# A change to a kernel

A Trainium2 kernel in raw Bass. Each change is traced through the code before it is run; then its result is given, and at the end why.

## The inputs

From the reference program:

~~~python
D_MODEL = 1024
BATCH = 1
SEQ = 256
DEPTH = 2
HEAD_DIM = 64
SWEEP_BLOCK = 128
RMS_EPS = 1e-6
NEG_INF = -1e30
MLA_HEADS = 8
MLA_Q_RANK = 256
MLA_KV_RANK = 128
MLA_NOPE = 64
MLA_ROPE = 32
MLA_V = 64
ROPE_THETA = 10000.0
SWA_HEADS = 8
SWA_KV_HEADS = 2
SWA_WINDOW = 128
MOBA_HEADS = 8
MOBA_BLOCK = 256
MOBA_TOPK = 3
SB_HEADS = 8
REL_BUCKETS = 32
REL_MAX_DIST = 2048
REL_HEADS = 8
N_GROUPS = 4
EXPERTS_PER_GROUP = 8
N_EXPERTS = N_GROUPS * EXPERTS_PER_GROUP
EXPERT_TOPK = 2
D_EXPERT = 256
MOE_CHUNK = 128
N_EVEN = (DEPTH + 1) // 2
N_ODD = DEPTH // 2
SWA_Q_W = SWA_HEADS * HEAD_DIM
SWA_KV_W = SWA_KV_HEADS * HEAD_DIM
IN_EVEN = MLA_Q_RANK + MLA_KV_RANK + MLA_ROPE + SWA_Q_W + 2 * SWA_KV_W
SPLIT_EVEN = (MLA_Q_RANK, MLA_Q_RANK + MLA_KV_RANK, MLA_Q_RANK + MLA_KV_RANK + MLA_ROPE,
              MLA_Q_RANK + MLA_KV_RANK + MLA_ROPE + SWA_Q_W,
              MLA_Q_RANK + MLA_KV_RANK + MLA_ROPE + SWA_Q_W + SWA_KV_W)
_drawn_inputs = setup_inputs
def setup_inputs(seed: int = 0) -> dict:
    key = jax.random.key(seed)
    k = jax.random.split(key, 21)
    f32 = jnp.float32
    nrm = lambda kk, shape, fan_in: jax.random.normal(kk, shape, f32) * fan_in ** -0.5
    gain = lambda kk, shape: 1.0 + 0.05 * jax.random.normal(kk, shape, f32)
    return {
        "x": jax.random.normal(k[0], (BATCH, SEQ, D_MODEL), f32),
        "norm_mix": gain(k[1], (DEPTH, D_MODEL)),
        "norm_ffn": gain(k[2], (DEPTH, D_MODEL)),
        "norm_final": gain(k[3], (D_MODEL,)),
        "rel_bias_table": 0.3 * jax.random.normal(k[4], (REL_BUCKETS, REL_HEADS), f32),
        "w_in_even": nrm(k[5], (N_EVEN, D_MODEL, IN_EVEN), D_MODEL),
        "g_mla_q": gain(k[6], (N_EVEN, MLA_Q_RANK)),
        "g_mla_kv": gain(k[7], (N_EVEN, MLA_KV_RANK)),
        "w_mla_qb": nrm(k[8], (N_EVEN, MLA_Q_RANK, MLA_HEADS * (MLA_NOPE + MLA_ROPE)), MLA_Q_RANK),
        "w_mla_kvb": nrm(k[9], (N_EVEN, MLA_KV_RANK, MLA_HEADS * (MLA_NOPE + MLA_V)), MLA_KV_RANK),
        "swa_sinks": 0.5 * jax.random.normal(k[10], (N_EVEN, SWA_HEADS), f32),
        "w_out_even": nrm(k[11], (N_EVEN, MIX_EVEN, D_MODEL), MIX_EVEN),
        "w_in_odd": nrm(k[12], (N_ODD, D_MODEL, IN_ODD), D_MODEL),
        "w_out_odd": nrm(k[13], (N_ODD, MIX_ODD, D_MODEL), MIX_ODD),
        "moe_w_group": nrm(k[14], (DEPTH, D_MODEL, N_GROUPS), D_MODEL),
        "moe_b_group": 0.01 * jax.random.normal(k[15], (DEPTH, N_GROUPS), f32),
        "moe_w_router": nrm(k[16], (DEPTH, D_MODEL, N_EXPERTS), D_MODEL),
        "moe_b_router": 0.01 * jax.random.normal(k[17], (DEPTH, N_EXPERTS), f32),
        "moe_w_gate": nrm(k[18], (DEPTH, N_EXPERTS, D_MODEL, D_EXPERT), D_MODEL),
        "moe_w_up": nrm(k[19], (DEPTH, N_EXPERTS, D_MODEL, D_EXPERT), D_MODEL),
        "moe_w_down": nrm(k[20], (DEPTH, N_EXPERTS, D_EXPERT, D_MODEL), D_EXPERT),
    }
def setup_inputs(seed=0):
    import zlib
    import numpy as np
    out = dict(_drawn_inputs(seed))
    spreads = {}
    factors = {'moe_b_group': 8.0, 'moe_b_router': 2.816}
    for name, (base, spread) in spreads.items():
        noise = np.random.default_rng([zlib.crc32(name.encode()), seed]).standard_normal(out[name].shape)
        drawn = base * np.exp(spread * noise) if base else spread * noise
        out[name] = __import__('jax').numpy.asarray(drawn.astype(out[name].dtype))
    for name, factor in factors.items():
        out[name] = (out[name] * factor).astype(out[name].dtype)
    return out
~~~

## The kernel

This version passes the check below. Parts that the changes do not touch are left out, as marked.

~~~python
from contextlib import ExitStack
import numpy as np
import concourse.bass as bass
from concourse import mybir
F32 = mybir.dt.float32
I32 = mybir.dt.int32
ALU = mybir.AluOpType
ACT = mybir.ActivationFunctionType
AX = mybir.AxisListType
P = 128
T = 256
TT = T // P
D = 1024
KD = D // P
HALF = D // 2
HEADS = 8
HD = 64
DEPTH = 2
EPS = 1e-6
NEG = -1e30
MLA_QR, MLA_KVR, ROPE = 256, 128, 32
MLA_SCALE = float(HD + ROPE) ** -0.5
HEAD_SCALE = float(HD) ** -0.5
WINDOW = 128
BUCKETS, MAX_DIST = 32, 2048
GROUPS, PER_GROUP = 4, 8
EXPERTS = GROUPS * PER_GROUP
NR = GROUPS + EXPERTS
FE = 256
SLOTS = 32
LOT = P // SLOTS
LOTS = EXPERTS // LOT
ROUNDS = T // SLOTS
BUILDS = LOTS + 1
RING = 6
SLOT_COLS = KD * HALF
BLK = T + P
def shape_constants():
# ... lines 39 to 54 left out
    one = np.ones((HD, T), np.float32)
# ... lines 56 to 89 left out
class Banks:
# ... lines 91 to 106 left out
    def read(self, eng, key):
        b, n = self.at[key]
        eng.wait_ge(self.full[b], n + 1)
        return self.t[b]
    def taken(self, eng, key):
        b, n = self.at[key]
        eng.wait_ge(self.free[b], n + 1)
    def release(self, ins, key):
        ins.then_inc(self.free[self.at[key][0]], 1)
class Steps:
    def __init__(self, sem):
        self.sem, self.n = sem, 0
    def __call__(self, eng, ins):
        self.n += 1
        ins.then_inc(self.sem, 1)
        eng.wait_ge(self.sem, self.n)
def trunk(nc, x, stream, kvb, router_w, params, table, consts, onehot, masks, w_gate, w_up, w_down, out, at):
    ctx = ExitStack()
    with ctx:
        def sb(name, shape, dt=F32):
            return ctx.enter_context(nc.sbuf_tensor(name, shape, dt))
        sems = {}
        def sem(name):
            if name not in sems:
                sems[name] = ctx.enter_context(nc.semaphore(name))
            return sems[name]
        B = Banks(nc, ctx)
        bank = B.t
        bias_rows = nc.dram_tensor("bias_rows", [2, HEADS, P * (BLK + 1)], F32, kind="Internal").ap()
        ring = sb("ring", [P, RING, SLOT_COLS])
        con = sb("con", [P, consts.shape[1]])
        par = sb("par", [P, PAR_COLS])
        rw = sb("rw", [P, DEPTH, KD, GROUPS + EXPERTS])
        tab = sb("tab", [BUCKETS, HEADS])
        hot = sb("hot", [BUCKETS, BLK])
        msk = sb("msk", [HEADS, 2, BLK])
        rows = sb("rows", [HEADS, 2, BLK])
# ... lines 144 to 151 stand in the diff
        v2 = sb("v2", [P, TT, 512])
        bias = sb("bias", [P, HEADS, BLK])
        sc = sb("sc", [P, 3, BLK])
        pr = sb("pr", [P, 3, BLK])
        cs = sb("cs", [P, 2, BLK])
        pt = sb("pt", [P, 2, BLK])
        nm = sb("nm", [P, 3, 10])
        nsink = sb("nsink", [P, HEADS])
        st = sb("st", [P, 16])
        lg = sb("lg", [P, TT, GROUPS + EXPERTS])
        mem = sb("mem", [P, TT, EXPERTS])
        nrounds = sb("nrounds", [P, 1], I32)
        rank = sb("rank", [P, TT, 2])
        base = sb("base", [P, TT, 2])
        gate = sb("gate", [P, TT, 2])
        cur = sb("cur", [P, TT, 2])
        sil = sb("sil", [P, 2, P])
        hT = sb("hT", [P, 2, P])
        def view(tile, a, shape):
            flat = tile[:, :, :].rearrange("p a b -> p (a b)")[:, a:a + int(np.prod(shape))]
# ... lines 172 to 178 stand in the diff
        rt = view(v1, 0, [16, TT, EXPERTS])
        sel = view(v2, 0, [TT, P])
        wsel = view(v2, TT * P, [TT * 2, P])
        wT = view(v2, 3 * TT * P, [T])
        xg = view(bias, 0, [KD, P])
        part = view(bias, D, [2, 512])
        ys = view(bias, 2 * D, [2, HALF])
        after = view(cs, 0, [BLK + 1])
        def c(name, rows_=slice(0, P)):
            return con[rows_, at[name][0]:at[name][1]]
        def pcol(name, k=None):
# ... lines 190 to 195 stand in the diff
        upto = []
        for l in range(DEPTH):
# ... lines 198 to 225 left out
            B.plan(("route parts", l), 1)
# ... lines 227 to 240 stand in the diff
                self.wsel_built = sem(f"{name}_wsel_built")
                self.sel_step = sem(f"{name}_sel_step")
                self.gathered = sem(f"{name}_gathered")
                self.x_ready = sem(f"{name}_x_ready")
                self.w_turned = sem(f"{name}_w_turned")
                self.w_ready = sem(f"{name}_w_ready")
                self.part_ready = sem(f"{name}_part_ready")
                self.summed = sem(f"{name}_summed")
                self.silu_ready = sem(f"{name}_silu_ready")
                self.h_ready = sem(f"{name}_h_ready")
                self.y_done = sem(f"{name}_y_done")
                self.y0_ready = sem(f"{name}_y0_ready")
# ... lines 253 to 263 stand in the diff
            if i == 0:
                eng.wait_ge(sem("x_loaded"), 16 * TT)
            elif i % 2:
# ... lines 267 to 276 stand in the diff
            return l == 1 and n >= HEADS
        def swa_head(n):
            return (n - HEADS) // 2 + 4 * (n % 2)
        def in1_reads(eng, e, which):
            dst = ([qT[:, 2 * i:2 * i + 2, :] for i in (0, 1)] + [kT[:, 2 * i:2 * i + 2, :] for i in (0, 1)]
                   + [v1[:, i, :] for i in range(TT)]
                   + [qT[:, 4 + 2 * i:6 + 2 * i, :] for i in (0, 1)] + [kT[:, 4 + 2 * i:6 + 2 * i, :] for i in (0, 1)]
                   + [v2[:, i, :] for i in range(TT)])
            for i in range(12):
                if i % 2 == which:
                    src = B.read(eng, ("in1", i))
# ... lines 288 to 290 left out
                        ins = e.activation(o, s, ACT.Copy)
# ... lines 292 to 300 stand in the diff
            act.wait_ge(q.summed, it * LOT + LOT)
            nc.scalar.activation(sil[:, :, :], bank[2][:, 0:2 * P].rearrange("p (j s) -> p j s", j=2),
                                 ACT.Silu).then_inc(q.silu_ready, 1)
            act.wait_ge(q.y_done, it + 1)
            nc.scalar.activation(ys[:, 0, :], bank[4][:, :], ACT.Copy).then_inc(q.y0_ready, 1)
        def route(dve, V, l, step):
            NG = GROUPS
            def wide(a, n):
                return a.unsqueeze(2).broadcast_to([P, TT, n])
# ... lines 310 to 314 left out
            ins = V.tensor_tensor(lg[:, :, :], src[:, 0:TT * HD].rearrange("p (t n) -> p t n", t=TT)[:, :, 0:NR],
                                  rb, ALU.add)
            B.release(ins, ("route", l))
            B.taken(dve, ("route", l))
            G, E = lg[:, :, 0:NG], lg[:, :, NG:]
            best = rt[:, 0, :, 0:8]
# ... lines 321 to 327 stand in the diff
                                                 in1=order, op0=ALU.is_equal, op1=ALU.mult)
                step(dve, ins)
                step(dve, V.tensor_reduce(col(1), tmp, AX.X, ALU.max))
                step(dve, V.tensor_tensor(mark, tmp, wide(col(1), n_), ALU.is_equal))
            first_max(G, 0, c("first4"), NG, rt[:, 2, :, 0:NG], rt[:, 3, :, 0:NG])
            step(dve, V.tensor_scalar(rt[:, 2, :, 0:NG], rt[:, 3, :, 0:NG], 1.0, -NEG, ALU.subtract, ALU.mult))
            step(dve, V.tensor_tensor(rt[:, 4, :, :].rearrange("p t (g e) -> p t g e", g=NG),
                                      E.rearrange("p t (g e) -> p t g e", g=NG),
                                      rt[:, 2, :, 0:NG].unsqueeze(3).broadcast_to([P, TT, NG, PER_GROUP]), ALU.add))
            step(dve, V.tensor_reduce(col(2), rt[:, 4, :, :], AX.X, ALU.max))
            first_max(rt[:, 4, :, :], 2, c("first32"), EXPERTS, rt[:, 5, :, :], rt[:, 6, :, :])
            step(dve, V.scalar_tensor_tensor(out=rt[:, 4, :, :], in0=rt[:, 6, :, :], scalar=3.0 * NEG,
                                             in1=rt[:, 4, :, :], op0=ALU.mult, op1=ALU.add))
# ... lines 341 to 347 stand in the diff
                                                 ALU.mult, ALU.add, dst[:, tt, i:i + 1])
                return ins
# ... lines 350 to 358 stand in the diff
            step(dve, V.tensor_tensor(gate[:, :, 1], gate[:, :, 0], st[:, 12:14], ALU.mult))
            src = B.read(dve, ("rank", l))
            for i in range(2):
                marked(rank, i, lambda tt: src[:, tt * EXPERTS:(tt + 1) * EXPERTS])
            ins = V.tensor_reduce(st[:, 14:15], src[:, TT * EXPERTS:(TT + 1) * EXPERTS], AX.X, ALU.max)
            B.release(ins, ("rank", l))
            B.taken(dve, ("rank", l))
# ... lines 366 to 372 stand in the diff
            ins = V.tensor_tensor(pos, base[:, :, :], rank[:, :, :], ALU.add)
            if later:
                yield V.tensor_scalar(under, rank[:, :, :], 0.0, AWAY, ALU.is_lt, ALU.mult)
                yield V.tensor_tensor(over, over, under, ALU.add)
            else:
                yield ins
            yield V.tensor_tensor(cur[:, :, :], pos, over, ALU.add)
# ... lines 380 to 382 left out
        def next_round(dve, V, l, r):
            s = sem(f"round_step{l}")
            n = (r - 1) * (PLACING + 1)
            V.tensor_scalar(rank[:, :, :], rank[:, :, :], float(SLOTS), None, ALU.subtract).then_inc(s, 1)
# ... lines 387 to 390 left out
        def pick(dve, V, q, n):
# ... lines 392 to 405 left out
            V.tensor_scalar(cur[:, :, :], cur[:, :, :], float(P), None, ALU.subtract).then_inc(q.sel_step, 1)
            dve.wait_ge(q.sel_step, n * 2 + 2)
            V.memset(st[:, 9:10], 0.0)
        def dve_lot(dve, V, q, it, n):
            l = q.l
            gain = par[:, PAR[f"gffn{l}"][0]:PAR[f"gffn{l}"][1]]
            for hf in range(2):
                dve.wait_ge(q.gathered, it * 2 + (hf + 1))
# ... lines 414 to 416 left out
            dve.wait_ge(q.w_turned, it + 1)
            V.tensor_copy(wT[:, :], bank[4][:, 0:T]).then_inc(q.w_ready, 1)
            pick(dve, V, q, n)
            dve.wait_ge(q.silu_ready, it + 1)
            V.tensor_tensor(hT[:, :, :], sil[:, :, :], bank[2][:, 2 * P:4 * P].rearrange("p (j s) -> p j s", j=2),
                            ALU.mult).then_inc(q.h_ready, 1)
            dve.wait_ge(q.freed[RING - 1], q.free_base[RING - 1] + 1 + it)
            V.tensor_copy(ys[:, 1, :], bank[5][:, :]).then_inc(q.y1_ready, 1)
            for hf in range(2):
                for tt in range(TT):
                    dve.wait_ge(q.combined, it * 4 + (2 * hf + tt + 1))
                    dst = h[:, tt, hf * HALF:(hf + 1) * HALF]
                    V.tensor_tensor(dst, dst, bank[6 + tt][:, :], ALU.add).then_inc(q.added, 1)
# ... lines 430 to 436 stand in the diff
            for hf in range(2):
                for k in range(4):
                    for tt in range(TT):
                        src = u[:, tt, :].rearrange("p (d k) -> p k d", k=KD)[:, 4 * hf + k, :]
# ... lines 441 to 448 left out
            def total(e):
                pe.wait_ge(q.part_ready, it * LOT + (e + 1))
                for j in range(4):
                    ins = mm(bank[2][:, j * P + e * SLOTS:j * P + (e + 1) * SLOTS],
# ... lines 453 to 469 stand in the diff
                    total(e - 1)
            total(LOT - 1)
            pe.wait_ge(q.h_ready, it + 1)
            pe.wait_ge(q.w_ready, it + 1)
            for pair in range(LOT // 2):
                s = LOT + pair
                pe.wait_ge(q.landed[s], q.land_base[s] + (it + 1) * 32)
                w = ring[:, s, :].rearrange("p (e j n) -> p e j n", e=2, j=2)
                for hf in range(2):
# ... lines 479 to 482 left out
                    if hf == 1:
                        ins.then_inc(q.freed[s], 1)
                    elif pair == 1:
                        ins.then_inc(q.y_done, 1)
            for hf in range(2):
                pe.wait_ge((q.y0_ready, q.y1_ready)[hf], it + 1)
                for tt in range(TT):
                    if hf:
                        pe.wait_ge(q.added, it * 4 + (tt + 1))
                    mm(bank[6 + tt][:, :], wT[:, tt * P:(tt + 1) * P], ys[:, hf, :], True, True)\
                        .then_inc(q.combined, 1)
# ... lines 494 to 506 stand in the diff
                    sp.wait_ge(q.freed[s], q.free_base[s] + it)
                    half = ring[:, s, :].rearrange("p (e j n) -> p e j n", e=2, j=2)
                    for e in range(2):
# ... lines 510 to 528 stand in the diff
                sp.dma_start(h[:, tt, :], x[0, tt * P:(tt + 1) * P, :]).then_inc(sem("x_loaded"), 16)
            sp.dma_start(par[:, 0:PAR_COLS - D], params[:, 0:PAR_COLS - D]).then_inc(sem("par_loaded"), 16)
            sp.dma_start(con[:, 0:P], consts[:, 0:P]).then_inc(sem("ident_loaded"), 16)
            half = SLOT_COLS // 2
            sp.dma_start(ring[:, 0, 0:half], stream[0, :, 0:half]).then_inc(sem("slot0_half_landed"), 16)
            sp.dma_start(ring[:, 0, half:], stream[0, :, half:]).then_inc(sem("slot0_landed"), 16)
            sp.dma_start(con[:, P:], consts[:, P:]).then_inc(sem("con_loaded"), 16)
            for s in (1, 2):
                sp.dma_start(ring[:, s, :], stream[s]).then_inc(sem(f"slot{s}_landed"), 16)
                if s == 1:
                    sp.dma_start(ring[:, 3, 0:1024], kvb).then_inc(sem("slot3_landed"), 16)
# ... lines 540 to 560 stand in the diff
                sp.dma_start(out[0, tt * P:(tt + 1) * P, :], u[:, tt, :]).then_inc(sem("stored"), 16)
            sp.wait_ge(sem("stored"), 16 * TT)
        @block.gpsimd
        def _(pool):
# ... lines 565 to 575 left out
                    pool.dma_start(bias[:, :, a:a + n], src_ap).then_inc(sem("bias_ready"), 16)
            spread(0)
            pool.wait_ge(sem("kr_parts"), 1)
# ... lines 579 to 585 stand in the diff
            step = Steps(sem("act_step"))
# ... lines 587 to 590 left out
            def norm_half(i):
                act.wait_ge(sem("eps_ready"), 1)
                nc.scalar.activation(st[:, 6:7], st[:, 8:9], ACT.Sqrt)
                h_complete(act, i)
                act.wait_ge(sem("h_read"), i)
                nc.scalar.activation(junk[:, :], h[:, 0, :], ACT.Square,
                                     accum_out=st[:, 0:1]).then_inc(sem("ss_act"), 1)
                act.wait_ge(sem("ss_act"), i + 1)
                act.wait_ge(sem("ss_dve"), i + 1)
                nc.scalar.activation(st[:, 2:4], st[:, 0:2], ACT.Sqrt, bias=st[:, 8:9],
                                     scale=1.0 / D).then_inc(sem("std_ready"), 1)
# ... lines 602 to 613 left out
            for l in range(DEPTH):
# ... lines 615 to 619 left out
                if l == 0:
# ... lines 621 to 631 left out
                    for i in range(4):
                        src = B.read(act, ("mk", i))
                        for j in range(2):
                            ins = nc.scalar.activation(kT[0:HD, 2 * i + j, :], src[HD * j:HD * (j + 1), 0:T], ACT.Copy)
# ... lines 636 to 638 left out
                for i in range(2 * HEADS + 2):
# ... lines 640 to 646 stand in the diff
                                                 accum_out=nm[:, j, 2:3])
                            ins = nc.scalar.activation(pr[:, j, T:BLK], sc[:, j, T:BLK], ACT.Exp,
                                                       bias=nm[:, j, 1:2], accum_out=nm[:, j, 3:4])
                            if l == 0 and i >= HEADS:
# ... lines 651 to 657 stand in the diff
                            nc.scalar.activation(pr[:, j, :], sc[:, j, :], ACT.Sigmoid, scale=-1.0)\
                              .then_inc(sem("left_ready"), 1)
                            nc.scalar.activation(sc[:, j, :], sc[:, j, :], ACT.Sigmoid)\
                              .then_inc(sem("share_ready"), 1)
                    if i >= 2:
                        n = i - 2
                        src = B.read(act, ("t", l, n))
# ... lines 665 to 670 left out
                uT_banks(l, "ffn")
# ... lines 672 to 690 stand in the diff
        @block.vector
        def _(dve):
            step = Steps(sem("dve_step"))
            V = nc.vector
            step(dve, V.memset(st[:, 8:9], EPS))
            V.memset(st[:, 9:10], 0.0).then_inc(sem("eps_ready"), 1)
# ... lines 697 to 707 left out
            def roots(i):
                h_complete(dve, i)
                V.tensor_tensor_reduce(u[:, 1, :], h[:, 1, :], h[:, 1, :], 1.0, 0.0, ALU.mult, ALU.add,
                                       st[:, 1:2]).then_inc(sem("ss_dve"), 1)
                dve.wait_ge(sem("std_ready"), i + 1)
                V.reciprocal(st[:, 4:6], st[:, 2:4]).then_inc(sem("rstd_ready"), 1)
                dve.wait_ge(sem("rstd_ready"), i + 1)
                dve.wait_ge(sem("ss_dve"), i + 1)
            def norm_turn(i, l, which):
                roots(i)
                V.tensor_scalar(u[:, 1, :], h[:, 1, :], st[:, 5:6], None, ALU.mult).then_inc(sem("u1_ready"), 1)
# ... lines 719 to 730 left out
            for l in range(DEPTH):
                norm_turn(2 * l, l, "mix")
                if l == 0:
# ... lines 734 to 763 left out
                    for i in range(4):
                        src = B.read(dve, ("mq", i))
                        ins = V.tensor_tensor(qT[:, 2 * i:2 * i + 2, :], src[:, :].rearrange("p (c t) -> p c t", c=2),
# ... lines 767 to 770 left out
                for i in range(2 * HEADS + 6):
                    if i < 2 * HEADS:
# ... lines 773 to 779 stand in the diff
                            scale, add = HEAD_SCALE, bias[:, swa_head(i), :]
                            dve.wait_ge(sem("bias_ready"), 32)
                        elif i < HEADS:
                            scale, add = HEAD_SCALE, bias[:, i, :]
                            dve.wait_ge(sem("bias_ready"), 64)
                        else:
                            scale, add = HEAD_SCALE, c("strict")
                        if is_sb(l, i):
                            ins = V.scalar_tensor_tensor(out=sc[:, j, :], in0=src[:, 0:BLK], scalar=scale, in1=add,
                                                         op0=ALU.mult, op1=ALU.add)
                            B.release(ins, ("s", l, i))
                        else:
                            for seg, (c0, c1) in enumerate(((0, T), (T, BLK))):
                                ins = V.tensor_tensor_reduce(sc[:, j, c0:c1], src[:, c0:c1], add[:, c0:c1], scale,
                                                             -3e38, ALU.add, ALU.max, nm[:, j, 8 + seg:9 + seg])
                            B.release(ins, ("s", l, i))
                            B.taken(dve, ("s", l, i))
# ... lines 797 to 803 stand in the diff
                        if n == HEADS:
# ... lines 805 to 811 left out
                        V.tensor_tensor(pr[:, j, :], sc[:, j, :], after[:, 1:BLK + 1], ALU.mult)\
# ... lines 813 to 825 stand in the diff
                        ins = V.tensor_copy(oT[:, n // 2, :], src[:, 0:T])
                        B.release(ins, ("o", l, n // 2))
                for i in range(4):
                    src = B.read(dve, ("out", l, i))
                    tt, hf = i // 2, i % 2
                    dst = h[:, tt, hf * HALF:(hf + 1) * HALF]
                    ins = V.tensor_tensor(dst, dst, src[:, :], ALU.add)
# ... lines 833 to 836 left out
                pick(dve, V, main[l], BUILDS * l)
# ... lines 838 to 844 stand in the diff
                        next_round(dve, V, l, r)
                        pick(dve, V, more[l], (r - 1) * BUILDS)
# ... lines 847 to 856 stand in the diff
                V.scalar_tensor_tensor(out=u[:, tt, :], in0=h[:, tt, :], scalar=st[:, 4 + tt:5 + tt],
# ... lines 858 to 860 left out
        def _(pe):
            spent = []
            def carry(ins):
                if spent:
                    ins.then_inc(sem(f"slot{spent.pop()}_freed"), 1)
# ... lines 866 to 898 left out
            for l in range(DEPTH):
# ... lines 900 to 960 left out
                else:
                    n = 0
                    for s in range(RING):
                        arrived(pe, ("in", 1), s)
                        w = win(s)
                        for i in range(2):
# ... lines 967 to 969 left out
                            else:
                                for j in range(2):
                                    ins = featured(o[:, j * T:(j + 1) * T], w, (2 * i + j) * P, P,
                                                   first=l if n == 0 and j == 0 else None)
# ... lines 974 to 1001 left out
                for i in range(2 * HEADS + 3):
# ... lines 1003 to 1005 left out
                    if 0 <= n < 2 * HEADS:
# ... lines 1007 to 1013 stand in the diff
                        nc.tensor.transpose(o[:, P:2 * P], w[:, 0:P], ident)
# ... lines 1015 to 1017 left out
                    if n >= 0:
# ... lines 1019 to 1021 left out
                        mm(o[p0:p0 + HD, 0:T], values(n, 0), pt[:, n % 2, 0:T], True, True)
# ... lines 1023 to 1029 stand in the diff
                    tt, hf = i // 2, i % 2
                    s = LOT + hf
# ... lines 1032 to 1034 left out
                    for k in range(KD):
# ... lines 1036 to 1063 left out
                ins = mm(o[:, 2 * EXPERTS:3 * EXPERTS], ones, mem[:, 1, :], False, True)
                B.written(ins, ("rank", l))
# ... lines 1066 to 1085 stand in the diff
    w0 = inp["w_in_even"][0]
    kr = MLA_QR + MLA_KVR
    half = ROPE // 2
    a, b = (kr, kr + half), (kr + half, kr + ROPE)
# ... lines 1090 to 1139 left out
~~~

## The check

Each version is built for the chip and then run in the instruction-level simulator with its race detector on. The run must end, and the outputs must be finite and agree with the reference within bounds. A version can fail by a data race, a semaphore race, a deadlock, NaN or inf, wrong values, a read of memory that it has not written, or a refusal by the build. The simulator fills memory that was never written with NaN and refuses most reads of bytes that still belong to an earlier tile. The race detector takes semaphore waits and drains, with what follows from them, as order. Queue order serves between TensorE's matmuls and transposes, except in the row-tile case below; on another engine it does not order a compute instruction's write after an earlier compute instruction's read, whatever the distance. It also counts as data races, when nothing orders them, two engines on one PSUM bank and 32-partition quadrant, reads included; two matmuls from different row tiles of one tiling mode into one bank and quadrant; and two Pool instructions in which different Q7 cores both read or both write the same 16 partitions, the cores being counted from each operand's start partition. A wait on an engine's compute instruction covers its earlier compute instructions. Most reads of SBUF or PSUM bytes last written under another tensor's name are refused, padding included.

## Change 1, to the kernel above

~~~diff
--- before.py
+++ after.py
@@ -144,8 +144,8 @@
         h = sb("h", [P, TT, D])
         u = sb("u", [P, TT, D])
         uT = sb("uT", [P, KD, T])
-        qT = sb("qT", [P, HEADS, T])
-        kT = sb("kT", [P, HEADS, T])
+        qk = sb("qk", [P, 2 * HEADS, T])
+        qT, kT = qk[:, 0:HEADS, :], qk[:, HEADS:, :]
         swq = sb("swq", [P, 4, T])
         swk = sb("swk", [P, T])
         v1 = sb("v1", [P, TT, 512])
@@ -172,7 +172,7 @@
             names = " ".join("abc"[:len(shape)])
             sizes = dict(zip("abc"[1:], shape[1:]))
             return flat.rearrange(f"p ({names}) -> p {names}", **sizes) if len(shape) > 1 else flat
-        junk = view(kT, 0, [D])
+        junk = view(sc, 0, [D])
         oT = view(u, 0, [KD, T])
         low, lowsq = sc[:, :, 0:T], pr[:, :, 0:T]
         lowr, krt = cs[:, :, 0:T], pt[:, :, 0:T]
@@ -190,6 +190,8 @@
             a, b = PAR[name]
             return par[:, a:b] if k is None else par[:, a + k:a + k + 1]
         ident, ones = c("ident"), c("ones")
+        def gate_up(e, odd):
+            return view(qk, 0, [SLOT_COLS]) if odd and e == 0 else ring[:, e, :]
         def win(s):
             return ring[:, s, :].rearrange("p (k n) -> p k n", k=KD)
         B.plan("rows", 7)
@@ -227,14 +229,17 @@
             B.plan(("route", l), 0)
             B.plan(("rank", l), 2)
             upto.append(list(B.uses))
-        moe1 = [2 + LOTS] * 4 + [3 + LOTS] * 2
-        moe0 = [1] * RING
-        land = {("in", 0): [0] * RING, ("moe", 0): [16] * RING,
-                ("in", 1): [16 + 32 * LOTS] * RING, ("out", 1): [32 + 32 * LOTS] * RING,
-                ("moe", 1): [32 + 32 * LOTS] * 4 + [48 + 32 * LOTS] * 2}
+        runs = [LOTS // 2] + [LOTS] * (RING - 1) + [LOTS // 2]
+        moe0 = [1] * RING + [0]
+        moe1 = [moe0[s] + runs[s] + (1, 1, 1, 1, 2, 2, 0)[s] for s in range(RING + 1)]
+        land = {("in", 0): [0] * RING, ("moe", 0): [16] * RING + [0],
+                ("in", 1): [16 + 32 * n for n in runs[:RING]], ("out", 1): [32 + 32 * n for n in runs[:RING]]}
+        land[("moe", 1)] = [land[("in", 1)][s] + (16, 16, 16, 16, 32, 32)[s] for s in range(RING)] + [32 * runs[RING]]
         def arrived(eng, phase, s):
             eng.wait_ge(sem(f"slot{s}_landed"), land[phase][s] + 16)
         class Set:
+            def use(self, e, odd, it, it2):
+                return (RING if odd else 0, it2) if e == 0 else (e, it)
             def __init__(self, name, l, ring_base, land_base, own):
                 self.name, self.l, self.free_base, self.land_base = name, l, ring_base, land_base
                 self.sel_built = sem(f"{name}_sel_built")
@@ -253,11 +258,11 @@
                 self.y1_ready = sem(f"{name}_y1_ready")
                 self.combined = sem(f"{name}_combined")
                 self.added = sem(f"{name}_added")
-                self.landed = [sem(f"{'more' + str(l) + '_' if own else ''}slot{s}_landed") for s in range(RING)]
-                self.freed = [sem(f"{'more' + str(l) + '_' if own else ''}slot{s}_freed") for s in range(RING)]
-        main = [Set("moe", l, [n - LOTS * l for n in (moe0, moe1)[l]],
-                    [n - 32 * LOTS * l for n in land[("moe", l)]], False) for l in range(DEPTH)]
-        more = [Set(f"more{l}", l, [1] * RING, [0] * RING, True) for l in range(DEPTH)]
+                self.landed = [sem(f"{'more' + str(l) + '_' if own else ''}slot{s}_landed") for s in range(RING + 1)]
+                self.freed = [sem(f"{'more' + str(l) + '_' if own else ''}slot{s}_freed") for s in range(RING + 1)]
+        main = [Set("moe", l, [a - n * l for a, n in zip((moe0, moe1)[l], runs)],
+                    [a - 32 * n * l for a, n in zip(land[("moe", l)], runs)], False) for l in range(DEPTH)]
+        more = [Set(f"more{l}", l, [1] * (RING + 1), [0] * (RING + 1), True) for l in range(DEPTH)]
         PLACING = 3
         AWAY = -65536.0
         def h_complete(eng, i):
@@ -267,10 +272,10 @@
                 for b in range(4):
                     B.taken(eng, ("out", i // 2, b))
             else:
-                eng.wait_ge(sem(f"moe_added{i // 2 - 1}"), 1)
+                eng.wait_ge(sem("moe_added"), i // 2)
         def pv_done(eng, l, n):
             if n % 2 == 0:
-                eng.wait_ge(sem(f"pv_even{l}"), n // 2 + 1)
+                eng.wait_ge(sem("pv_even"), HEADS * l + n // 2 + 1)
             else:
                 B.read(eng, ("o", l, n // 2))
         def is_sb(l, n):
@@ -292,9 +297,10 @@
                     else:
                         ins = e.tensor_copy(o, s)
                     B.release(ins, ("in1", i))
-        def act_lot(act, q, it):
+        def act_lot(act, q, it, it2, odd):
             for e in range(LOT):
-                act.wait_ge(q.freed[e], q.free_base[e] + 1 + it)
+                s, n = q.use(e, odd, it, it2)
+                act.wait_ge(q.freed[s], q.free_base[s] + 1 + n)
                 if e >= 2:
                     act.wait_ge(q.summed, it * LOT + (e - 1))
                 nc.scalar.activation(part[:, e % 2, :], bank[e % 2][:, :], ACT.Copy).then_inc(q.part_ready, 1)
@@ -321,7 +327,7 @@
             def col(i):
                 return best[:, :, i]
             step(dve, V.tensor_reduce(col(0), G, AX.X, ALU.max))
-            V.tensor_tensor(rt[:, 1, :, 0:NG], G, wide(col(0), NG), ALU.subtract).then_inc(sem(f"glog_ready{l}"), 1)
+            V.tensor_tensor(rt[:, 1, :, 0:NG], G, wide(col(0), NG), ALU.subtract).then_inc(sem("glog_ready"), 1)
             def first_max(x_, top, order, n_, tmp, mark):
                 for tt in range(TT):
                     ins = V.scalar_tensor_tensor(out=tmp[:, tt, :], in0=x_[:, tt, :], scalar=best[:, tt, top:top + 1],
@@ -341,7 +347,7 @@
             step(dve, V.tensor_reduce(col(3), rt[:, 4, :, :], AX.X, ALU.max))
             first_max(rt[:, 4, :, :], 3, c("first32"), EXPERTS, rt[:, 5, :, :], rt[:, 7, :, :])
             V.tensor_tensor(mem[:, :, :], rt[:, 6, :, :], rt[:, 7, :, :], ALU.add).then_inc(sem("members"), 1)
-            V.tensor_tensor(st[:, 10:12], col(3), col(2), ALU.subtract).then_inc(sem(f"gap_ready{l}"), 1)
+            V.tensor_tensor(st[:, 10:12], col(3), col(2), ALU.subtract).then_inc(sem("gap_ready"), 1)
             def marked(dst, i, values):
                 for tt in range(TT):
                     ins = V.tensor_tensor_reduce(rt[:, 8 + i, tt, :], rt[:, 6 + i, tt, :], values(tt), 1.0, 0.0,
@@ -350,9 +356,9 @@
             for i in range(2):
                 ins = marked(base, i, lambda tt: c("slot0"))
             step(dve, ins)
-            dve.wait_ge(sem(f"gexp_ready{l}"), 1)
+            dve.wait_ge(sem("gexp_ready"), l + 1)
             step(dve, V.tensor_reduce(col(4), rt[:, 1, :, 0:NG], AX.X, ALU.add))
-            dve.wait_ge(sem(f"gapexp_ready{l}"), 1)
+            dve.wait_ge(sem("gapexp_ready"), l + 1)
             step(dve, V.scalar_tensor_tensor(out=col(5), in0=st[:, 12:14], scalar=1.0, in1=col(4),
                                              op0=ALU.add, op1=ALU.mult))
             step(dve, V.reciprocal(gate[:, :, 0], col(5)))
@@ -366,7 +372,7 @@
         def count_rounds(dve, V, l, step):
             step(dve, V.tensor_scalar(rt[:, 10, 0, 0:ROUNDS - 1], c("limits"), st[:, 14:15], None, ALU.is_lt))
             step(dve, V.tensor_reduce(st[:, 15:16], rt[:, 10, 0, 0:ROUNDS - 1], AX.X, ALU.add))
-            V.tensor_scalar(nrounds[:, :], st[:, 15:16], 1.0, None, ALU.add).then_inc(sem(f"rounds_known{l}"), 1)
+            V.tensor_scalar(nrounds[:, :], st[:, 15:16], 1.0, None, ALU.add).then_inc(sem("rounds_known"), 1)
         def placing(V, later):
             over, pos, under = rt[:, 11, :, 0:2], rt[:, 12, :, 0:2], rt[:, 13, :, 0:2]
             V.tensor_scalar(over, rank[:, :, :], float(SLOTS), AWAY, ALU.is_ge, ALU.mult)
@@ -430,7 +436,7 @@
         def keep_warm(n, o):
             for _ in range(n):
                 nc.tensor.matmul(o[:, 0:T], ident, con[:, 0:T], start=True, stop=True)
-        def pe_lot(pe, q, it, n):
+        def pe_lot(pe, q, it, it2, odd, n):
             def mm(o, lhsT, rhs, start, stop, **kw):
                 return nc.tensor.matmul(o, lhsT, rhs, start=start, stop=stop, **kw)
             pe.wait_ge(q.sel_built, n + 1)
@@ -453,17 +459,18 @@
                              part[:, e % 2, j * P:(j + 1) * P], c("stack"), True, True)
                 ins.then_inc(q.summed, 1)
             for e in range(LOT):
-                pe.wait_ge(q.landed[e], q.land_base[e] + (it + 1) * 32)
+                s, before = q.use(e, odd, it, it2)
+                pe.wait_ge(q.landed[s], q.land_base[s] + (before + 1) * 32)
                 if e >= 2:
                     pe.wait_ge(q.part_ready, it * LOT + (e - 1))
-                w = ring[:, e, :].rearrange("p (w k f) -> p k w f", w=2, k=KD)
+                w = gate_up(e, odd).rearrange("p (w k f) -> p k w f", w=2, k=KD)
                 for k in range(KD):
                     if e == 0 and k % 4 == 0:
                         pe.wait_ge(q.x_ready, it * 2 + (k // 4 + 1))
                     cg = SLOTS * (k % 4)
                     ins = mm(bank[e % 2][cg:cg + SLOTS, :].rearrange("p (w f) -> p w f", w=2),
                              xg[:, k, e * SLOTS:(e + 1) * SLOTS], w[:, k], k < 4, k >= 4)
-                ins.then_inc(q.freed[e], 1)
+                ins.then_inc(q.freed[s], 1)
                 if e == 0:
                     turn_w()
                 else:
@@ -494,13 +501,17 @@
         block = ctx.enter_context(nc.Block())
         @block.sync
         def _(sp):
-            def up_loads(q, it, g):
-                for e in range(LOT):
-                    sp.wait_ge(q.freed[e], q.free_base[e] + it)
-                    half = ring[:, e, :].rearrange("p (w n) -> p w n", w=2)
+            def up_loads(q, it, it2, odd, g, experts=range(LOT), first=False):
+                for e in experts:
+                    s, n = q.use(e, odd, it, it2)
+                    if first:
+                        B.read(sp, ("s", q.l, 2 * HEADS - 1))
+                    else:
+                        sp.wait_ge(q.freed[s], q.free_base[s] + n)
+                    half = gate_up(e, odd).rearrange("p (w n) -> p w n", w=2)
                     for w, src in enumerate((w_gate, w_up)):
                         one = src[q.l, bass.ds(g * LOT + e, 1)].rearrange("e (p k) f -> p (e k f)", k=KD)
-                        sp.dma_start(half[:, w, :], one).then_inc(q.landed[e], 16)
+                        sp.dma_start(half[:, w, :], one).then_inc(q.landed[s], 16)
             def down_loads(q, it, g):
                 for pair in range(LOT // 2):
                     s = LOT + pair
@@ -510,19 +521,31 @@
                         one = w_down[q.l, bass.ds(g * LOT + 2 * pair + e, 1)]
                         sp.dma_start(half[:, e], one.rearrange("e (j p) d -> p (e j) d", p=P))\
                           .then_inc(q.landed[s], 16)
-            def expert_loads(q, it, g):
-                up_loads(q, it, g)
+            def expert_loads(q, it, it2, odd, g):
+                up_loads(q, it, it2, odd, g)
                 down_loads(q, it, g)
+            def first_ahead(l):
+                up_loads(main[l], LOTS * l + 1, LOTS // 2 * l, 1, 1, experts=(0,), first=True)
+            def experts_from_first(l):
+                it, it2 = LOTS * l, LOTS // 2 * l
+                down_loads(main[l], it, 0)
+                up_loads(main[l], it + 1, it2, 1, 1, experts=range(1, LOT))
+                down_loads(main[l], it + 1, 1)
+                with sp.Fori(1, LOTS // 2) as g2:
+                    for odd in range(2):
+                        expert_loads(main[l], it + g2 * 2 + odd, it2 + g2, odd, g2 * 2 + odd)
             def more_rounds(l):
-                sp.wait_ge(sem(f"rounds_known{l}"), 1)
+                sp.wait_ge(sem("rounds_known"), l + 1)
                 r_end = sp.value_load(nrounds[0:1, 0:1], min_val=1, max_val=ROUNDS)
                 with sp.If(r_end > 1):
-                    for s in range(RING):
-                        sp.wait_ge(main[l].freed[s], main[l].free_base[s] + LOTS * (l + 1))
+                    for s in range(RING + 1):
+                        sp.wait_ge(main[l].freed[s], main[l].free_base[s] + runs[s] * (l + 1))
                     with sp.Fori(1, r_end) as r:
-                        with sp.Fori(0, LOTS) as g:
-                            expert_loads(more[l], (r - 1) * LOTS + g, g)
-                    sp.wait_ge(sem(f"moe_added{l}"), 1)
+                        with sp.Fori(0, LOTS // 2) as g2:
+                            for odd in range(2):
+                                expert_loads(more[l], (r - 1) * LOTS + g2 * 2 + odd, (r - 1) * (LOTS // 2) + g2,
+                                             odd, g2 * 2 + odd)
+                    sp.wait_ge(sem("moe_added"), l + 1)
                 with sp.Else():
                     sp.nop()
             for tt in range(TT):
@@ -540,21 +563,19 @@
             for s in range(LOT, RING):
                 sp.dma_start(ring[:, s, :], stream[s - 1]).then_inc(sem(f"slot{s}_landed"), 16)
             sp.dma_start(par[:, PAR_COLS - D:], params[:, PAR_COLS - D:]).then_inc(sem("gfinal_loaded"), 16)
-            up_loads(main[0], 0, 0)
-            down_loads(main[0], 0, 0)
-            with sp.Fori(1, LOTS) as g:
-                expert_loads(main[0], g, g)
+            up_loads(main[0], 0, 0, 0, 0)
+            first_ahead(0)
+            experts_from_first(0)
             more_rounds(0)
             for s in range(RING):
-                sp.wait_ge(sem(f"slot{s}_freed"), moe0[s] + LOTS)
+                sp.wait_ge(sem(f"slot{s}_freed"), moe0[s] + runs[s])
                 sp.dma_start(ring[:, s, :], stream[5 + s]).then_inc(sem(f"slot{s}_landed"), 16)
-            up_loads(main[1], LOTS, 0)
+            up_loads(main[1], LOTS, LOTS // 2, 0, 0)
             for s in range(LOT, RING):
-                sp.wait_ge(sem(f"slot{s}_freed"), moe0[s] + LOTS + 1)
+                sp.wait_ge(sem(f"slot{s}_freed"), moe0[s] + runs[s] + 1)
                 sp.dma_start(ring[:, s, :], stream[11 + s - LOT]).then_inc(sem(f"slot{s}_landed"), 16)
-            down_loads(main[1], LOTS, 0)
-            with sp.Fori(1, LOTS) as g:
-                expert_loads(main[1], LOTS + g, g)
+            first_ahead(1)
+            experts_from_first(1)
             more_rounds(1)
             for tt in range(TT):
                 sp.wait_ge(sem("final_ready"), tt + 1)
@@ -579,7 +600,7 @@
             B.taken(pool, ("low", 3))
             src = [krt[HD:P, i, :].unsqueeze(1).broadcast_to([HD, HEADS, T]) for i in range(2)]
             nc.gpsimd.tensor_tensor(kT[HD:P, :, :], src[0], src[1], ALU.add).then_inc(sem("kr_ready"), 1)
-            pool.wait_ge(sem("moe_added0"), 1)
+            pool.wait_ge(sem("moe_added"), 1)
             spread(1)
         @block.scalar
         def _(act):
@@ -640,7 +661,7 @@
                     if i < 2 * HEADS:
                         j = i % 3
                         if not is_sb(l, i):
-                            act.wait_ge(sem(f"max_ready{l}"), i + 1)
+                            act.wait_ge(sem("max_ready"), 2 * HEADS * l + i + 1)
                             if i >= 3:
                                 B.read(act, ("t", l, i - 3))
                             nc.scalar.activation(pr[:, j, 0:T], sc[:, j, 0:T], ACT.Exp, bias=nm[:, j, 0:1],
@@ -651,7 +672,7 @@
                                 hh = swa_head(i)
                                 ins = nc.scalar.activation(nm[:, j, 4:6], nm[:, j, 0:2], ACT.Exp,
                                                            bias=pcol("sinks", hh))
-                            ins.then_inc(sem(f"exp_ready{l}"), 1)
+                            ins.then_inc(sem("exp_ready"), 1)
                         else:
                             B.taken(act, ("s", l, i))
                             B.read(act, ("t", l, i - 3))
@@ -672,19 +693,22 @@
                 src = B.read(act, ("route parts", l))
                 nc.scalar.activation(part[0:NR, 0, T:2 * T], src[HD:HD + NR, 0:T], ACT.Copy)\
                   .then_inc(sem("logits1_ready"), 1)
-                act.wait_ge(sem(f"glog_ready{l}"), 1)
+                act.wait_ge(sem("glog_ready"), l + 1)
                 nc.scalar.activation(rt[:, 1, :, 0:GROUPS], rt[:, 1, :, 0:GROUPS], ACT.Exp)\
-                  .then_inc(sem(f"gexp_ready{l}"), 1)
-                act.wait_ge(sem(f"gap_ready{l}"), 1)
-                nc.scalar.activation(st[:, 12:14], st[:, 10:12], ACT.Exp).then_inc(sem(f"gapexp_ready{l}"), 1)
-                with act.Fori(0, LOTS) as g:
-                    act_lot(act, main[l], LOTS * l + g)
-                act.wait_ge(sem(f"rounds_known{l}"), 1)
+                  .then_inc(sem("gexp_ready"), 1)
+                act.wait_ge(sem("gap_ready"), l + 1)
+                nc.scalar.activation(st[:, 12:14], st[:, 10:12], ACT.Exp).then_inc(sem("gapexp_ready"), 1)
+                with act.Fori(0, LOTS // 2) as g2:
+                    for odd in range(2):
+                        act_lot(act, main[l], LOTS * l + g2 * 2 + odd, LOTS // 2 * l + g2, odd)
+                act.wait_ge(sem("rounds_known"), l + 1)
                 r_end = act.value_load(nrounds[0:1, 0:1], min_val=1, max_val=ROUNDS)
                 with act.If(r_end > 1):
                     with act.Fori(1, r_end) as r:
-                        with act.Fori(0, LOTS) as g:
-                            act_lot(act, more[l], (r - 1) * LOTS + g)
+                        with act.Fori(0, LOTS // 2) as g2:
+                            for odd in range(2):
+                                act_lot(act, more[l], (r - 1) * LOTS + g2 * 2 + odd,
+                                        (r - 1) * (LOTS // 2) + g2, odd)
                 with act.Else():
                     act.nop()
             norm_half(2 * DEPTH)
@@ -773,7 +797,7 @@
                         j = i % 3
                         src = B.read(dve, ("s", l, i))
                         if i >= 3 and not is_sb(l, i - 3):
-                            dve.wait_ge(sem(f"exp_ready{l}"), i - 2)
+                            dve.wait_ge(sem("exp_ready"), 2 * HEADS * l + i - 2)
                         if l == 0 and i < HEADS:
                             scale, add = MLA_SCALE, c("causal")
                         elif l == 0:
@@ -797,7 +821,7 @@
                             sink = nsink[:, swa_head(i):swa_head(i) + 1] if l == 0 and i >= HEADS else None
                             ins = V.tensor_scalar(nm[:, j, 0:2], nm[:, j, 8:10], -1.0, sink, ALU.mult,
                                                   *(() if sink is None else (ALU.min,)))
-                            ins.then_inc(sem(f"max_ready{l}"), 1)
+                            ins.then_inc(sem("max_ready"), 1)
                     n = i - 1
                     if is_sb(l, n) and n < 2 * HEADS:
                         j = n % 3
@@ -813,13 +837,13 @@
                          .then_inc(sem("sb_ready"), 1)
                     elif 0 <= n < 2 * HEADS:
                         j = n % 3
-                        dve.wait_ge(sem(f"exp_ready{l}"), n + 1)
+                        dve.wait_ge(sem("exp_ready"), 2 * HEADS * l + n + 1)
                         if l == 0 and n >= HEADS:
                             step(dve, V.tensor_tensor(nm[:, j, 2:4], nm[:, j, 2:4], nm[:, j, 4:6], ALU.add))
                         step(dve, V.reciprocal(nm[:, j, 6:8], nm[:, j, 2:4]))
                         V.tensor_scalar(pr[:, j, 0:T], pr[:, j, 0:T], nm[:, j, 6:7], None, ALU.mult)
                         V.tensor_scalar(pr[:, j, T:BLK], pr[:, j, T:BLK], nm[:, j, 7:8], None, ALU.mult)\
-                         .then_inc(sem(f"p_ready{l}"), 1)
+                         .then_inc(sem("p_ready"), 1)
                     n = i - 4
                     if n >= 1 and n % 2 == 1 and n < 2 * HEADS:
                         src = B.read(dve, ("o", l, n // 2))
@@ -838,7 +862,7 @@
                 count_rounds(dve, V, l, step)
                 with dve.Fori(0, LOTS) as g:
                     dve_lot(dve, V, main[l], LOTS * l + g, BUILDS * l + g + 1)
-                dve.wait_ge(sem(f"rounds_known{l}"), 1)
+                dve.wait_ge(sem("rounds_known"), l + 1)
                 r_end = dve.value_load(nrounds[0:1, 0:1], min_val=1, max_val=ROUNDS)
                 with dve.If(r_end > 1):
                     with dve.Fori(1, r_end) as r:
@@ -847,10 +871,10 @@
                         with dve.Fori(0, LOTS) as g:
                             dve_lot(dve, V, more[l], (r - 1) * LOTS + g, (r - 1) * BUILDS + g + 1)
                         dve.wait_ge(more[l].added, r * (LOTS * 4))
-                    V.memset(st[:, 9:10], 0.0).then_inc(sem(f"moe_added{l}"), 1)
+                    V.memset(st[:, 9:10], 0.0).then_inc(sem("moe_added"), 1)
                 with dve.Else():
                     dve.wait_ge(main[l].added, LOTS * (l + 1) * 4)
-                    V.memset(st[:, 9:10], 0.0).then_inc(sem(f"moe_added{l}"), 1)
+                    V.memset(st[:, 9:10], 0.0).then_inc(sem("moe_added"), 1)
             roots(2 * DEPTH)
             dve.wait_ge(sem("gfinal_loaded"), 16)
             for tt in range(TT):
@@ -1007,7 +1031,7 @@
                         if is_sb(l, n):
                             pe.wait_ge(sem("sb_ready"), n - HEADS + 1)
                         else:
-                            pe.wait_ge(sem(f"p_ready{l}"), n + 1)
+                            pe.wait_ge(sem("p_ready"), 2 * HEADS * l + n + 1)
                         w = pr[:, n % 3, :]
                         o = B.begin(pe, ("t", l, n))
                         nc.tensor.transpose(o[:, 0:P], w[:, T:BLK], ident)
@@ -1023,7 +1047,7 @@
                         ins = mm(o[p0:p0 + HD, P:T], values(n, 1), pt[:, n % 2, T:BLK], False, True,
                                  skip_group_check=True)
                         if n % 2 == 0:
-                            ins.then_inc(sem(f"pv_even{l}"), 1)
+                            ins.then_inc(sem("pv_even"), 1)
                         else:
                             B.written(ins, ("o", l, n // 2))
                 for i in range(4):
@@ -1066,20 +1090,24 @@
                 keep_warm(4, bank[7])
                 for b in range(8):
                     pe.wait_ge(B.free[b], upto[l][b])
-                with pe.Fori(0, LOTS) as g:
-                    pe_lot(pe, main[l], LOTS * l + g, BUILDS * l + g)
-                pe.wait_ge(sem(f"rounds_known{l}"), 1)
+                with pe.Fori(0, LOTS // 2) as g2:
+                    for odd in range(2):
+                        pe_lot(pe, main[l], LOTS * l + g2 * 2 + odd, LOTS // 2 * l + g2, odd,
+                               BUILDS * l + g2 * 2 + odd)
+                pe.wait_ge(sem("rounds_known"), l + 1)
                 r_end = pe.value_load(nrounds[0:1, 0:1], min_val=1, max_val=ROUNDS)
                 with pe.If(r_end > 1):
-                    for s in range(RING):
+                    for s in range(RING + 1):
                         pe.sem_inc(more[l].freed[s], 1)
                     pe.wait_ge(main[l].added, LOTS * (l + 1) * 4)
                     with pe.Fori(1, r_end) as r:
-                        with pe.Fori(0, LOTS) as g:
-                            pe_lot(pe, more[l], (r - 1) * LOTS + g, (r - 1) * BUILDS + g)
+                        with pe.Fori(0, LOTS // 2) as g2:
+                            for odd in range(2):
+                                pe_lot(pe, more[l], (r - 1) * LOTS + g2 * 2 + odd,
+                                       (r - 1) * (LOTS // 2) + g2, odd, (r - 1) * BUILDS + g2 * 2 + odd)
                 with pe.Else():
                     pe.nop()
-                pe.wait_ge(sem(f"moe_added{l}"), 1)
+                pe.wait_ge(sem("moe_added"), l + 1)
 def _stream(inp):
     def cols(w, parts):
         return np.ascontiguousarray(np.concatenate([w[:, a:b] for a, b in parts], 1)).reshape(P, -1)
~~~

### Trace

1. The diff, hunk by hunk.
- Buffers: `qT` and `kT` become halves of a new `qk` [P, 16, 256].
- `junk` moves from `kT` to `sc`.
- `gate_up` names `qk` as the gate/up buffer for expert 0 of odd lots.
- `runs`, `moe0`, `moe1` and `land` gain a seventh slot; `Set.use` picks slot and count.
- `landed`/`freed` grow to 7 entries.
- About ten per-layer semaphores become one each, with counts raised by layer.
- `act_lot`, `pe_lot`, `up_loads` take `it2, odd`; loops run `LOTS // 2` trips of two lots.
- `first_ahead` loads lot 1's expert 0 after `B.read(sp, ("s", q.l, 2 * HEADS - 1))`.

2. Shapes. `SLOT_COLS` = 8·512 = 4096 and `qk` holds 16·256 = 4096 floats per partition, so `view(qk, 0, [SLOT_COLS])` fits exactly. It is two-dimensional, as `ring[:, e, :]` is, so "p (w k f) -> p k w f" gives 2·8·256, and `half[:, w, :]` is 2048 wide. The total space equals the two old tensors. `junk` takes 1024 of `sc`'s 3·384 = 1152. All fit.

3. Slot counts, layer 0. `runs` = [4,8,8,8,8,8,4]; `moe0` = [1,1,1,1,1,1,0], and `free_base` equals `moe0`.
- Lot 0, expert 0: slot 0, `it2` 0, SP waits freed ≥ 1, which the projection supplies. PE waits landed ≥ 16 + 32 = 48.
- Lot 1, expert 0: slot 6, SP waits on the scores only; PE waits landed ≥ 32; Act waits freed ≥ 1, given by PE's `ins.then_inc(q.freed[s], 1)`.
- Lot 2: slot 0, `it2` 1, SP waits freed ≥ 2, met by lot 0.
- Lot 3: slot 6, SP waits freed ≥ 1, met by lot 1; PE waits landed ≥ 64.
- Lot 7: slot 6, SP waits 3, PE waits 128.
- Experts 1 to 3 keep `it`: SP waits 1 + it.

Two loads onto slot 6 are never in flight together for different lots, so a full count means both halves landed.

4. Slot counts, layer 1. `moe1` = [6,10,10,10,11,11,4], so `free_base` = [2,2,2,2,3,3,0].
- Slot 0 at lot 8, `it2` 4: wait 6 = 1 + 4 + 1 for the projection weight. Reached.
- Slot 1: 2 + 8 = 10. Slots 4 and 5: 3 + 8 = 11 = 1 + 8 + input + output weights.
- Landed, slot 0: land 16 + 128 + 16 = 160, base 32; PE waits 32 + 5·32 = 192, which is 160 + 32.
- Slots 4, 5: land 304, base 48, first wait 48 + 9·32 = 336. Correct.
- Slot 6: base 0, first wait 160 after the 128 of layer 0; SP's next load waits freed ≥ 5 = 4 + 1.

The stream reloads wait `moe0[s] + runs[s]`: 5 for slot 0 and 9 for others, then 10 for slots 4 and 5. All agree.

5. Can the early load into `qk` overtake a reader of `qT` or `kT`? It follows the filled bank of the last head's scores. The Trainium skill (the TensorE page) says matmuls complete in program order, so that increment covers every earlier score matmul. In layer 0 the writers of `qT` and `kT` on Pool, Act and DVE precede those matmuls through their own waits. The `values` operands lie in `v1` and `v2`. The printed lines show no later reader of `qT` or `kT`. The full-count wait closes it.

6. Does layer 1 overwrite `qk` while an odd lot still reads it? `in1_reads` waits on `B.read(eng, ("in1", i))`, filled by PE matmuls that come after `pe.wait_ge(sem("moe_added"), l + 1)` and after all lots in PE order. The DMA into `qk` was waited on by PE through `landed`. The write is ordered after read and load. In the extra rounds the lots run before the same `moe_added`, so that case is covered too.

7. Is `junk` in `sc` safe? `norm_half(1)` and `norm_half(3)` write it after `h_complete`, which takes all four `("out", l, b)` banks released by DVE's adds. Those adds follow DVE's reads of `sc` (`sc[:, j, :], after[...]`), and DVE had waited on Act's exponentials and sigmoids. PE's use of `low` precedes the scores that overwrite it. After `junk`, Act waits `ss_act` before `std_ready`, and DVE waits `std_ready` before writing scores or `low`. The MoE views lie in `v1`, `v2`, `bias` and `qk`, none in `sc`. Lines 602 to 613, which might also use `junk`, are left out.

8. Merged semaphores. `max_ready`, `exp_ready` and `p_ready` get 16 increments in layer 0, since `is_sb` is false throughout, then 8 in layer 1. The waits are 16·l + i + 1: 17 to 24 in layer 1, all supplied. DVE's `2 * HEADS * l + i - 2` is head i−3's count: 17 at i = 3. `pv_even` gets 8 per layer, matching `HEADS * l + n // 2 + 1`. `glog_ready`, `gexp_ready`, `gap_ready`, `gapexp_ready`, `rounds_known` and `moe_added` get one per layer, with waits of l + 1. `h_complete` has `i // 2`: 1 at i = 2, 2 at i = 4. Each is incremented by one engine in order, and `moe_added` once whichever branch runs. No count can be met by the wrong increment.

9. Could SP's new order hang? Layer 0: lot 0 up, scores wait, down, lot 1. Of SP's loads, scores need only ones issued earlier, and the output weights in slots 4 and 5 are already issued. Layer 1: the output weights are issued before `first_ahead(1)`; slots 4 and 5 come free by projection matmuls. Lot 1's experts 1 to 3 wait freed ≥ 2, from lot 0, whose downs are issued before that. The loop from g2 = 1 to 3 covers g = 2 to 7, so every lot is loaded once. No cycle appears.

10. The extra rounds: `more` bases are 1 and 0; PE gives one increment to all seven freed semaphores. With r = 1, g2 = 0, odd: SP waits freed[6] ≥ 1, PE waits landed ≥ 32, Act waits freed ≥ 2. Round 2 starts at `it2` = 4: SP waits 5 = 1 + 4. The guard before it waits slot 0 ≥ 5 and slot 6 ≥ 4 in layer 0, then 10 and 8 in layer 1, all reached. DVE still loops per lot with the same `it`, and its `freed[RING - 1]` wait uses slot 5, which runs every lot.

11. Other counts. Names: six semaphores are added (landed and freed of slot 6, three sets), while ten per-layer ones go, so the total falls. `act_lot` and `pe_lot` keep their bank order; in `act_lot` only the freed wait for expert 0 changes, and its semaphore is posted by that expert's last matmul.

12. Forecast: no fault is found on any traced path. The riskiest access is the early DMA into `qk`; `B.read(sp, ("s", q.l, 2 * HEADS - 1))` closes it, and `moe_added` closes the way back. What remains is a left-out line that may touch `kT`, `junk` or an old semaphore name. A pass is expected.

Verdict before the run: it passes the check (chance of passing: 88 in 100).

### Result

The version failed with a data race.

~~~text
RaceCondition: Single-core race (core 0)
WRITE(bias) without proper synchronization with prior op READ(bias) which is PE instruction #402, but this WRITE is only synchronized with PE instructions through #401. The current op is SDMA packets on SWDGE queue 0 (qPoolDynamic) engines 0,1,2,3,4,5,6,7,8,9,10,11,12,13,14,15 (#4 on engine 0).
Prior Instruction I-3118 :  PE Matmult out=[dt.float32@bank7_set:[[512, 128], [1, 512]]] in=[dt.float32@bias_set+2048:[[3072, 128], [1, 512]], dt.float32@v2_set+896:[[1024, 128], [1, 128]]] start_tensor_calc=True stop_tensor_calc=True tile_size=(128, 128) tile_position=(0, 0)  update:S[moe_combined]++1
Current Instruction I-689 :  PL DMACopy wait:S[moe_added]>=1 out=[dt.float32@bias_set:[[3072, 128], [384, 8], [1, 256]]] in=[dt.float32@bias_rows_set+394367:[[384, 128], [49280, 8], [1, 256]]] queue=qPoolDynamic mode=Copy oob_is_err=True cce_op=AluOpType.bypass single_packet=False ant_dge_precooked=False  update:S[bias_ready]+=16
~~~

## Trying a fix

The message says that the second layer's Pool DMA into `bias`, waiting `S[moe_added]>=1`, races with PE #402. That matmul reads `ys` half 0 (`bias` + 2048) and `wT` block `tt` = 1 (`v2` + 896). Only #401, likely the `tt` = 0 matmul, is covered. `Set` builds `self.added` as `sem(f"{name}_added")`, and `main` has the name "moe", so this is `moe_added` already. Dropping the layer from `moe_added{l}` made both counters one semaphore. DVE's first add, after `combined` 1, therefore lifts it to 1, long before the closing memset. `h_complete`, SP, PE and DVE's own `added` waits share the mixed counts. The two counters need distinct names. Renaming in `Set` separates every use with one line; the other merged names match no printed one.

~~~diff
--- before.py
+++ after.py
@@ -258,5 +258,5 @@
                 self.y1_ready = sem(f"{name}_y1_ready")
                 self.combined = sem(f"{name}_combined")
-                self.added = sem(f"{name}_added")
+                self.added = sem(f"{name}_half_added")
                 self.landed = [sem(f"{'more' + str(l) + '_' if own else ''}slot{s}_landed") for s in range(RING + 1)]
                 self.freed = [sem(f"{'more' + str(l) + '_' if own else ''}slot{s}_freed") for s in range(RING + 1)]
~~~

With `moe_half_added` counting the adds, `moe_added` again rises only at each layer's closing memset, so Pool's wait covers all 32 combining matmuls of layer 0 and any extra round. Waits of 1 and 2 then match. One semaphore name is added, against ten per-layer ones merged away and six for slot 6. What could still show is a fault that the early race hid, in the layer 1 reuse of `qk`, in `junk`, or in a left-out line. Chance of passing: 89 in 100.

The patched version passed the check.

The run confirms that separating the two counters closes the reported race, and the check found no second fault behind it; the patched version was not run on a chip. The patch cures the fault, adds no order beyond what the change meant, and gives up nothing of it. "ten per-layer ones merged away" holds for the patched version; in the failing one eleven names went. That left-out lines never name the old counter was assumed, not printed.

## Why change 1 failed

The rule that decides is in the code: `sem` returns the stored semaphore for a name it has already made, and a wait for at least a count is met by increments from any source. Before the change the digit in `moe_added0` and `moe_added1` kept the layer flags apart from the counter in `Set`. A chip is harmed too: the DMA would overwrite `xg`, `part` and `ys` while lots still use them.

The trace in hindsight. Step 8 went wrong: "`moe_added` get one per layer" and "No count can be met by the wrong increment". It checked arithmetic but never asked whether the merged name already existed, though `self.added = sem(f"{name}_added")` and `Set("moe", l, ...)` are both printed. Its "`moe_added` once whichever branch runs" is false as well, since 32 adds per layer raise it too.

Step 6 leaned on `pe.wait_ge(sem("moe_added"), l + 1)`, which can pass after the first adds. PE's own order still puts its lots before the projection, but that wait by itself no longer covers DVE's last adds to `h`. `h_complete` at `i` 2 likewise passes early, so the next norm on Act may read a half-summed `h` (not run). The flag's extra increment also puts PE's layer 1 `q.added` waits one ahead (not run).

Step 7 visited `norm_half(1)` and `norm_half(3)`, not 2 and 4. Step 11 miscounted names: in the failing version eleven go, since the merged `moe_added` adds none. Step 12 repeats the error in "no fault is found on any traced path" and "`moe_added` closes the way back": the order of PE's own instructions closes that way, not the semaphore.

To carry over. When a change renames or merges semaphores that are looked up by name, compare each new name with every name already in use, both those written out and those built from a format string, expanded with its real arguments. Then count all increments on it, not only those of the renamed flag.
